# A change to a kernel

A Trainium2 kernel in Tile. Each change is traced through the code before it is run; then its result is given, and at the end why.

## The inputs

From the reference program:

~~~python
D_MODEL = 1024
BATCH = 1
SEQ = 2048
DEPTH = 2
DEC_BATCH = 8
DEC_SEQ = 16
PAST_LEN = 128
CHUNK = 64
D_PLE = 256
A_HEADS = 8
A_KV_HEADS = 2
A_HEAD_DIM = 64
A_GROUP = A_HEADS // A_KV_HEADS
A_WIDTH = A_HEADS * A_HEAD_DIM
A_KV_WIDTH = A_KV_HEADS * A_HEAD_DIM
WINDOW = 128
WINDOW_CHUNKS = WINDOW // CHUNK
ROT_DIM = A_HEAD_DIM // 4
ROPE_THETA = 500000.0
B_HEADS = 4
B_KEY_DIM = 64
B_VAL_DIM = 128
B_QK_WIDTH = B_HEADS * B_KEY_DIM
B_WIDTH = B_HEADS * B_VAL_DIM
GATE_RANK = 16
GATE_TAU = 16.0
GLA_BLOCK = 16
D_MIX = A_WIDTH + B_WIDTH
IN_SPLITS = (A_WIDTH, A_KV_WIDTH, A_KV_WIDTH, A_WIDTH, B_QK_WIDTH, B_QK_WIDTH, B_WIDTH, B_WIDTH, GATE_RANK)
IN_COLS = sum(IN_SPLITS)
NEG_INF = -1e30
kernel_name = "hymba_swa_sink_gla_streaming_step"
_drawn_inputs = setup_inputs
def setup_inputs(seed: int = 0) -> dict:
    key = jax.random.key(seed)
    ks = jax.random.split(key, 20)
    f32 = jnp.float32
    nrm = lambda k, shape, s: jax.random.normal(k, shape, f32) * s
    swa_rows = min(WINDOW, PAST_LEN)
    return {
        "x_prompt": nrm(ks[0], (BATCH, SEQ, D_MODEL), 1.0),
        "x_sample": nrm(ks[1], (DEC_BATCH, DEC_SEQ, D_MODEL), 1.0),
        "cache_k": nrm(ks[2], (DEPTH, DEC_BATCH, swa_rows, A_KV_HEADS, A_HEAD_DIM), 1.0),
        "cache_v": nrm(ks[3], (DEPTH, DEC_BATCH, swa_rows, A_KV_HEADS, A_HEAD_DIM), 1.0),
        "state_gla": nrm(ks[4], (DEPTH, DEC_BATCH, B_HEADS, B_KEY_DIM, B_VAL_DIM), 0.5),
        "p_prompt": nrm(ks[5], (DEPTH, BATCH, SEQ, D_PLE), 1.0),
        "p_sample": nrm(ks[6], (DEPTH, DEC_BATCH, DEC_SEQ, D_PLE), 1.0),
        "norm_g": 1.0 + nrm(ks[7], (DEPTH, D_MODEL), 0.02),
        "w_in": nrm(ks[8], (DEPTH, D_MODEL, IN_COLS), D_MODEL ** -0.5),
        "q_norm_g": 1.0 + nrm(ks[9], (DEPTH, A_HEAD_DIM), 0.02),
        "k_norm_g": 1.0 + nrm(ks[10], (DEPTH, A_HEAD_DIM), 0.02),
        "sinks": nrm(ks[11], (DEPTH, A_HEADS), 0.5),
        "w_gate_up": nrm(ks[12], (DEPTH, GATE_RANK, B_QK_WIDTH), GATE_RANK ** -0.5),
        "b_gate": nrm(ks[13], (DEPTH, B_QK_WIDTH), 0.1),
        "gla_norm_g": 1.0 + nrm(ks[14], (DEPTH, B_VAL_DIM), 0.02),
        "w_out": nrm(ks[15], (DEPTH, D_MIX, D_MODEL), D_MIX ** -0.5),
        "pe_norm_g": 1.0 + nrm(ks[16], (DEPTH, D_MODEL), 0.02),
        "w_pe": nrm(ks[17], (DEPTH, D_PLE, D_MODEL), D_PLE ** -0.5),
        "w_pg": nrm(ks[18], (DEPTH, D_MODEL, D_MODEL), D_MODEL ** -0.5),
    }
def setup_inputs(seed=0):
    import zlib
    import numpy as np
    out = dict(_drawn_inputs(seed))
    spreads = {}
    factors = {'q_norm_g': 33.356, 'sinks': 200.0, 'gla_norm_g': 5.758, 'pe_norm_g': 48.473}
    for name, (base, spread) in spreads.items():
        noise = np.random.default_rng([zlib.crc32(name.encode()), seed]).standard_normal(out[name].shape)
        drawn = base * np.exp(spread * noise) if base else spread * noise
        out[name] = __import__('jax').numpy.asarray(drawn.astype(out[name].dtype))
    for name, factor in factors.items():
        out[name] = (out[name] * factor).astype(out[name].dtype)
    return out
~~~

## The kernel

This version passes the check below. Parts that the changes do not touch are left out, as marked.

~~~python
from collections import deque
from contextlib import ExitStack
import concourse.bass as bass
import concourse.tile as tile
from concourse import mybir
from concourse._compat import with_exitstack
F32 = mybir.dt.float32
F32R = mybir.dt.float32r
U8 = mybir.dt.uint8
ACTF = mybir.ActivationFunctionType
ALU = mybir.AluOpType
AX = mybir.AxisListType
DEPTH = 2
TT = 128
NT = 17
NP = 16
KD = 8
GROUPS = [[0, 1, 2], [3, 4, 5, 6], [7, 8, 9, 10], [11, 12, 13], [14, 15, 16]]
GC = (0, 2)
Z = dict(pga=1, pqk=1, pvb=2, pgb=3, po=2, pG=2, pgb0=2, lanes=2, keepk=2, keepq=0, tga=2, wo=0, y1=1, y2=1, y3=2, ya=1, yb=1,
         raw=4, hx=3, glaord=0, vbe=1, pgm=0, po0=6, wah=0, th=3, e=2, po2=1)
GMAX = 512
EPS = 1e-6
IN_BLOCKS = [("kv", 272), ("q0", 256), ("q1", 256), ("ga0", 256), ("ga1", 256), ("qb", 256), ("kb", 256),
             ("vb0", 256), ("vb1", 256), ("gb0", 256), ("gb1", 256)]
IN_OFF = {}
_o = 0
for _n, _w in IN_BLOCKS:
    IN_OFF[_n] = (_o, _w)
    _o += 8 * _w
IN_TOT = _o
V_NG, V_PG, V_BG, V_GG, V_GQ, V_GK, V_SP, V_SS = 0, 8, 16, 18, 19, 83, 147, 151
V_TOT = 153
C_ID, C_COS, C_SIN, C_OH = 0, 128, 128 + NT * 16, 128 + 2 * NT * 16
C_TOT = C_OH + 8
def subs_of(n):
    return [(0, n)]
@with_exitstack
def hybrid_step(ctx: ExitStack, tc: tile.TileContext, a: dict, o: dict):
    nc = tc.nc
    V, A, G, PE, SP = nc.vector, nc.scalar, nc.gpsimd, nc.tensor, nc.sync
    const = ctx.enter_context(tc.tile_pool(name="const", bufs=1))
    xt_p = ctx.enter_context(tc.tile_pool(name="xt", bufs=1))
    w_p = ctx.enter_context(tc.tile_pool(name="w", bufs=2))
    dram = ctx.enter_context(tc.tile_pool(name="dram", bufs=1, space=bass.MemoryType.DRAM))
    ps_m = ctx.enter_context(tc.tile_pool(name="ps_m", bufs=2, space=bass.MemoryType.PSUM))
    ps_s = ctx.enter_context(tc.tile_pool(name="ps_s", bufs=2, space=bass.MemoryType.PSUM))
    ps_t = ctx.enter_context(tc.tile_pool(name="ps_t", bufs=2, space=bass.MemoryType.PSUM))
    ps_o = ctx.enter_context(tc.tile_pool(name="ps_o", bufs=2, space=bass.MemoryType.PSUM))
    cst = const.tile([128, C_TOT], F32, name="cst")
    vec = const.tile([128, DEPTH, V_TOT], F32, name="vec")
    wgu = const.tile([96, DEPTH, 256], F32R, name="wgu")
    ab3 = [const.tile([128, 96], F32, name=f"ab{i}") for i in range(3)]
    mk = const.tile([128, 2, 128], U8, name="mk")
    ones_r = const.tile([128, 128], F32R, name="ones_r")
    epst = const.tile([128, 1], F32, name="epst")
    onet = const.tile([128, 1], F32, name="onet")
    mhalf = const.tile([128, 8], F32, name="mhalf")
    at_sb = [const.tile([128, 4, 128], F32, name=f"at{i}") for i in range(2)]
    kc = const.tile([128, 128], F32, name="kc")
    vc = const.tile([128, 128], F32, name="vc")
    ident = cst[:, C_ID:C_ID + 128]
    vb_p = ctx.enter_context(tc.tile_pool(name="vbp", bufs=1))
    hbuf = dram.tile([128, KD, NT * TT], F32, name="hbuf")
    def cos_of(t):
        return cst[:, C_COS + 16 * t:C_COS + 16 * t + 16]
    def sin_of(t):
        return cst[:, C_SIN + 16 * t:C_SIN + 16 * t + 16]
    def ptt(out, in0, in1, op1, eng=None):
        (eng or G).tensor_tensor(out=out, in0=in0, in1=in1, op=op1)
    def pm(n=512):
        return ps_m.tile([128, n], F32, tag="mm", name="mm")
    rot = [0]
    def pw(n=512):
        rot[0] += 1
        p, tg = ((ps_m, "mm"), (ps_s, "s"), (ps_m, "mm"), (ps_o, "o"), (ps_s, "s"), (ps_o, "o"))[rot[0] % 6]
        return p.tile([128, n], F32, tag=tg, name="pw")
    def po2(shape):
        return [ps_o.tile(shape, F32, tag="o", name="o") for _ in range(2)]
    def ps2(shape):
        return [ps_s.tile(shape, F32, tag="s", name="s") for _ in range(2)]
    def pt(shape):
        return ps_t.tile(shape, F32, tag="t", name="t")
# ... lines 84 to 104 left out
    raws = {}
    st = dict(dma=0, split=0, blk=0)
    RAW = Z["raw"]
    def w_dma(upto):
        while st["dma"] < min(upto, len(pieces)):
            bi, k0, src, wd = pieces[st["dma"]]
            r = w_p.tile([128, 2, wd], F32, tag="raw", name="raw", bufs=RAW)
            SP.dma_start(out=r, in_=src)
            raws[st["dma"]] = r
            st["dma"] += 1
    def w_split(n=1):
        for _ in range(n):
# ... lines 117 to 121 left out
            if bi not in wtiles:
                K = plan[bi][3]
                wtiles[bi] = w_p.tile([128, 2, K, wd], F32R, tag="w" if K == 8 else "we", name="w", bufs=2)
            w = wtiles[bi]
            r = raws.pop(i)
            A.activation(out=w[:, 0, k0:k0 + 2, :], in_=r, func=ACTF.Copy)
            ptt(w[:, 1, k0:k0 + 2, :], r, w[:, 0, k0:k0 + 2, :], ALU.subtract, V)
            st["split"] += 1
            w_dma(i + 1 + RAW)
    def w_get(l, gi, nm):
        bi = st["blk"]
        assert plan[bi][:3] == (l, gi, nm), (plan[bi][:3], l, gi, nm)
        while st["split"] <= last_piece[bi]:
            w_split()
        st["blk"] += 1
        return wtiles.pop(bi)
    def w_ahead(nblocks, frac):
        b0 = st["blk"]
        b1 = min(b0 + nblocks, len(plan)) - 1
        if b0 >= len(plan):
            return
        tgt = first_piece[b0] + -(-int(frac * 100) * (last_piece[b1] + 1 - first_piece[b0]) // 100)
        while st["split"] < min(tgt, last_piece[b1] + 1):
            w_split()
    bg = deque()
    act = deque()
    def pump(n=1):
        for _ in range(n):
            while len(act) < Z["lanes"] and bg:
                act.append(bg.popleft())
            if not act:
                return
            g = act.popleft()
            try:
                next(g)
                act.append(g)
            except StopIteration:
                pass
    def run(g):
        while True:
            try:
                next(g)
            except StopIteration as e:
                return e.value
    def drain():
        while bg or act:
            pump()
    def mean_square(pool, acc, n):
        ah = pool.tile([128, 2, GMAX], F32R, tag="ah", name="ah", bufs=1)
        A.activation(out=ah[:, 0, :n], in_=acc[:, :n], func=ACTF.Copy)
        ptt(ah[:, 1, :n], acc[:, :n], ah[:, 0, :n], ALU.subtract, V)
        yield
        yield
        ps = pt([128, n])
        PE.matmul(out=ps, lhsT=ones_r, rhs=ah[:, 0, :n], start=True, stop=False)
        PE.matmul(out=ps, lhsT=ones_r, rhs=ah[:, 1, :n], start=False, stop=True)
        return ps
    def rstd_rows(ps, y, r, n):
        A.activation(out=y[:, :n], in_=ps, func=ACTF.Ln, bias=epst)
        A.activation(out=y[:, :n], in_=y[:, :n], func=ACTF.Exp, scale=-0.5)
        V.tensor_tensor(out=r[:, :n], in0=y[:, :n], in1=y[:, :n], op=ALU.mult)
        V.scalar_tensor_tensor(out=r[:, :n], in0=ps, scalar=EPS, in1=r[:, :n], op0=ALU.add, op1=ALU.mult)
        V.tensor_scalar(out=r[:, :n], in0=r[:, :n], scalar1=-0.5, scalar2=1.5, op0=ALU.mult, op1=ALU.add)
        V.tensor_tensor(out=r[:, :n], in0=r[:, :n], in1=y[:, :n], op=ALU.mult)
    def rstd_cols(pool, ps, n):
        nt = n // TT
        pd = pool.tile([128, GMAX // TT, TT], F32, tag="pd", name="pd", bufs=1)
        V.tensor_tensor(out=pd[:, :nt], in0=ps.rearrange("p (t i) -> p t i", i=TT),
                        in1=ident.unsqueeze(1).to_broadcast([128, nt, TT]), op=ALU.mult)
        c = const.tile([128, 6, 4], F32, tag="cols", name="cols", bufs=2)
        V.tensor_reduce(out=c[:, 5, :nt], in_=pd[:, :nt], axis=AX.X, op=ALU.add)
        G.tensor_scalar(out=c[:, 5, :nt], in0=c[:, 5, :nt], scalar1=EPS, scalar2=None, op0=ALU.add)
        G.tensor_tensor(out=c[:, 0, :nt], in0=c[:, 5, :nt], in1=mhalf[:, :nt], op=ALU.pow)
        G.tensor_scalar(out=c[:, 1, :nt], in0=c[:, 0, :nt], scalar1=0.5, scalar2=None, op0=ALU.mult)
        G.tensor_scalar(out=c[:, 2, :nt], in0=c[:, 5, :nt], scalar1=EPS, scalar2=None, op0=ALU.mult)
        G.tensor_scalar(out=c[:, 3, :nt], in0=c[:, 5, :nt], scalar1=4.0 / 128, scalar2=None, op0=ALU.mult)
        G.tensor_scalar(out=c[:, 4, :nt], in0=c[:, 5, :nt], scalar1=4 * EPS, scalar2=None, op0=ALU.mult)
        return c
    def xt_tiles(s):
        return [xt_p.tile([128, 4, 2, GMAX], F32R, tag=f"{s}{i}", name=f"{s}{i}") for i in range(2)]
    def acc_square(pool, acc, src, n, first, eng=None):
        if first:
            A.activation(out=acc[:, :n], in_=src, func=ACTF.Square)
        else:
            s = pool.tile([128, GMAX], F32, tag="sq", name="sq", bufs=2)
            A.activation(out=s[:, :n], in_=src, func=ACTF.Square)
            ptt(acc[:, :n], s[:, :n], acc[:, :n], ALU.add, eng)
    def prep_x(pool, l, gi, slot, out, whole=False):
        n = len(GROUPS[gi]) * TT
        t0 = GROUPS[gi][0] * TT
        src = a["h"] if l == 0 else hbuf
        acc = pool.tile([128, GMAX], F32, tag="xacc", name="xacc", bufs=1)
        if whole:
            full = pool.tile([128, KD, n], F32, tag="hfull", name="hfull", bufs=1)
            for k in range(0, KD, 2):
                (SP, A, SP, A)[k // 2].dma_start(out=full[:, k:k + 2, :], in_=src[:, k:k + 2, t0:t0 + n])
        def load(k):
            if whole:
                return full[:, k, :]
            t = pool.tile([128, GMAX], F32, tag="hx", name="hx", bufs=Z["hx"])
            SP.dma_start(out=t[:, :n], in_=src[:, k, t0:t0 + n])
            return t
        q = [load(k) for k in range(3)]
        yield
        xt = xt_tiles(slot)
        for k in range(KD):
            t = q.pop(0)
            g = vec[:, l, V_NG + k:V_NG + k + 1]
            h = xt[k // 4][:, k % 4, 0, :n]
            A.activation(out=h, in_=t[:, :n], func=ACTF.Copy, scale=g)
            V.scalar_tensor_tensor(out=xt[k // 4][:, k % 4, 1, :n], in0=t[:, :n], scalar=g, in1=h,
                                   op0=ALU.mult, op1=ALU.subtract)
            acc_square(pool, acc, t[:, :n], n, k == 0, V if whole else G)
            if k + 3 < KD:
                q.append(load(k + 3))
            yield
        ps = yield from mean_square(pool, acc, n)
        cols = rstd_cols(pool, ps, n)
        rb = vb_p.tile([128, GMAX], F32, tag="vb", name="rb", bufs=1)
        y = pool.tile([128, GMAX], F32, tag="pd", name="nyx", bufs=1)
        rstd_rows(ps, y, rb, n)
        out += [xt, cols, rb]
    def mm3(out, sides):
        last = len(sides) - 1
        for i, (sh, sl, mh, ml) in enumerate(sides):
            PE.matmul(out=out, lhsT=sh, rhs=mh, start=(i == 0), stop=False)
            PE.matmul(out=out, lhsT=sh, rhs=ml, start=False, stop=False)
            PE.matmul(out=out, lhsT=sl, rhs=mh, start=False, stop=(i == last))
    def unit_b(xt, w, ti, c0, cn, ps_=None):
        ps = (ps_ or pm)(cn)
        s = slice(ti * TT, ti * TT + TT)
        mm3(ps, [(xt[k // 4][:, k % 4, 0, s], xt[k // 4][:, k % 4, 1, s], w[:, 0, k, c0:c0 + cn], w[:, 1, k, c0:c0 + cn])
                 for k in range(KD)])
        return ps
    def unit_a(xt, w, m, s0, sn, ps_=None):
        ps = (ps_ or pm)(sn)
        c = slice(m * 128, m * 128 + 128)
        mm3(ps, [(w[:, 0, k, c], w[:, 1, k, c], xt[k // 4][:, k % 4, 0, s0:s0 + sn], xt[k // 4][:, k % 4, 1, s0:s0 + sn])
                 for k in range(KD)])
        return ps
    def phase_in(l, gi, ip, xn, mslot, S_in):
        tiles = GROUPS[gi]
        nt = len(tiles)
        n = nt * TT
        subs = subs_of(n)
        kT = ip.tile([128, 5, 128], F32, tag="kT", name="kT", bufs=1)
        vT = ip.tile([128, 5, 128], F32, tag="vT", name="vT", bufs=1)
        bs = ip.tile([128, 4, 2, 128], F32, tag="bs", name="bs", bufs=1)
        qkb = ip.tile([128, 2, 4, 2, 128], F32, tag="qkb", name="qkb", bufs=1)
        xt, cols, rb = xn
        abT = ip.tile([96, GMAX], F32R, tag="ga_t", name="abT", bufs=Z["th"])
        qs = xt_p.tile([128, 2, 4, 512], F32, tag=f"{mslot}1", name="qs")
        qT = qs[:, 0]
        sga = qs[:, 1].rearrange("p t c -> p (t c)").rearrange("p (j n) -> p j n", j=4)
        mix0 = xt_p.tile([128, 4, 2, GMAX], F32R, tag=f"{mslot}0", name="mix0")
        mixes = [mix0, None]
        if gi > 0:
            G.tensor_copy(kT[:, 0, :], kc)
            G.tensor_copy(vT[:, 0, :], vc)
        def is_sample(t):
            return t == NP
        def qk_norm(ps, nh, g, ti, y=None):
            t = tiles[ti]
            w = nh * 64
            sq = ip.tile([128, 256], F32, tag="qsq", name="qsq", bufs=1)
            A.activation(out=sq[:, :w], in_=ps[:, :w], func=ACTF.Square)
            rs = ip.tile([128, 4], F32, tag="qrs", name="qrs", bufs=2)
# ... lines 289 to 292 left out
            if y is None:
                y = ip.tile([128, 4, 64], F32, tag="qy", name="qy", bufs=4)
# ... lines 295 to 297 left out
            rt = ip.tile([128, 2, 4, 16], F32, tag="qrt", name="qrt", bufs=2)
# ... lines 299 to 305 left out
        late = deque()
        def tick(keep=Z["keepk"]):
            while len(late) > keep:
                late.popleft()()
        w = w_get(l, gi, "kv")
        if l == 0 and gi == 0:
            kvs = [pw(272) for _ in tiles]
            for k in range(KD):
                for ti in range(nt):
                    s = slice(ti * TT, ti * TT + TT)
                    xh, xl = xt[k // 4][:, k % 4, 0, s], xt[k // 4][:, k % 4, 1, s]
                    PE.matmul(out=kvs[ti], lhsT=xh, rhs=w[:, 0, k], start=(k == 0), stop=False)
                    PE.matmul(out=kvs[ti], lhsT=xh, rhs=w[:, 1, k], start=False, stop=False)
                    PE.matmul(out=kvs[ti], lhsT=xl, rhs=w[:, 0, k], start=False, stop=(k == KD - 1))
        for ti, t in enumerate(tiles):
            w_ahead(1, (ti + 1 + Z["wo"]) / nt)
            ps = kvs[ti] if l == 0 and gi == 0 else unit_b(xt, w, ti, 0, 272, pw)
            y = qk_norm(ps, 2, vec[:, l, V_GK:V_GK + 64], ti)
            r = cols[:, 0, ti:ti + 1]
            A.activation(out=vT[:, ti + 1, :], in_=ps[:, 128:256], func=ACTF.Copy, scale=r)
            ab = ab3[ti % 3]
            for c in (0, 64):
                A.activation(out=ab[:, c:c + 16].bitcast(F32R), in_=ps[:, 256:272], func=ACTF.Copy, scale=r)
            V.scalar_tensor_tensor(out=ab[:, 32:48], in0=ps[:, 256:272], scalar=r, in1=ab[:, 0:16],
                                   op0=ALU.mult, op1=ALU.subtract)
            def fin(ti=ti, t=t, y=y, ab=ab):
                p = pt([128, 2, 128])
                PE.transpose(out=p[:, 0, :], in_=y[:, 0:2, :].rearrange("p h d -> p (h d)"), identity=ident)
                PE.transpose(out=p[0:96, 1, :], in_=ab, identity=ident)
                A.activation(out=kT[:, ti + 1, :], in_=p[:, 0, :], func=ACTF.Copy)
                V.tensor_copy(abT[:, ti * TT:ti * TT + TT], p[0:96, 1, :])
                if t == NP - 1:
                    SP.dma_start(out=o["kp"][l], in_=y[:, 0:2, :].rearrange("p h d -> p (h d)"))
                    SP.dma_start(out=o["vp"][l], in_=vT[:, ti + 1, :])
                if is_sample(t):
                    SP.dma_start(out=o["ks"][l], in_=y[:, 0:2, :].rearrange("p h d -> p (h d)"))
                    SP.dma_start(out=o["vs"][l], in_=vT[:, ti + 1, :])
            late.append(fin)
            tick()
        for b in range(2):
            w = w_get(l, gi, f"q{b}")
            yq = ip.tile([128, 4, 4, 64], F32, tag="E", name="yq", bufs=2)
            for ti, t in enumerate(tiles):
                w_ahead(1, (ti + 1 + Z["wo"]) / nt)
                ps = unit_b(xt, w, ti, 0, 256, pw)
                y = qk_norm(ps, 4, vec[:, l, V_GQ:V_GQ + 64], ti, yq[:, ti])
                def fin(ti=ti, t=t, y=y, b=b):
                    p = pt([128, 2, 128])
                    for j in range(2):
                        PE.transpose(out=p[:, j, :], in_=y[:, 2 * j:2 * j + 2, :].rearrange("p h d -> p (h d)"), identity=ident)
                    C = 8 if is_sample(t) else 2
                    A.activation(out=qT[:, ti].rearrange("p (c j i) -> p j c i", c=C, j=4)[:, 2 * b:2 * b + 2],
                                 in_=p.rearrange("p j (c i) -> p j c i", c=C), func=ACTF.Copy)
                late.append(fin)
                tick(nt + Z["keepq"])
                if b == GC[0] and ti == min(GC[1], nt - 1):
                    late.append(lambda: gate_chain(l, ip, nt, n, subs, abT, bs, tiles))
        while len(late) > nt + Z["keepq"]:
            late.popleft()()
        if tiles[-1] < NP - 1:
            G.tensor_copy(kc, kT[:, nt, :])
            G.tensor_copy(vc, vT[:, nt, :])
        done = dict(attn=0, ga=False, S=S_in, g2={})
        def softmax(ps_list, P, sink4, wd_of, nco):
            mx = ip.tile([128, 4], F32, tag="mx", name="mx", bufs=2)
            nm = ip.tile([128, 4], F32, tag="nm", name="nm", bufs=2)
            den = ip.tile([128, 2, 4], F32, tag="den", name="den", bufs=2)
            for i, ps in enumerate(ps_list):
                if wd_of is None:
                    V.tensor_reduce(out=mx[:, 2 * i:2 * i + 2], in_=ps, axis=AX.X, op=ALU.max)
                else:
                    for c in range(2):
                        V.tensor_reduce(out=mx[:, 2 * i + c:2 * i + c + 1], in_=ps[:, c, :wd_of[c]], axis=AX.X, op=ALU.max)
# ... lines 379 to 383 left out
            for i, ps in enumerate(ps_list):
                for c in range(2):
                    e = 2 * i + c
                    wd = ps.shape[2] if wd_of is None else wd_of[c]
                    p0 = 0 if wd_of is None else 128 - 64 * c
                    A.activation(out=P[:, e, p0:p0 + wd], in_=ps[:, c, :wd], func=ACTF.Exp, scale=0.125,
                                 bias=nm[:, e:e + 1], accum_out=den[:, 0, e:e + 1])
            A.activation(out=den[:, 1], in_=den[:, 1], func=ACTF.Exp)
            V.tensor_tensor(out=den[:, 0], in0=den[:, 0], in1=den[:, 1], op=ALU.add)
            V.reciprocal(out=den[:, 0], in_=den[:, 0])
            for e in range(4):
                wd = P.shape[2] if wd_of is None else wd_of[e % 2]
                p0 = 0 if wd_of is None else 128 - 64 * (e % 2)
                V.tensor_scalar(out=P[:, e, p0:p0 + wd], in0=P[:, e, p0:p0 + wd], scalar1=den[:, 0, e:e + 1], scalar2=0.5,
                                op0=ALU.mult, op1=ALU.mult)
        def gate_mix(ot, ti, C):
            tmp = ip.tile([128, 4, 128], F32, tag="ga_t", name="ga_t", bufs=Z["th"])
            s = slice(ti * TT, ti * TT + TT)
            tv = tmp.rearrange("p j (c i) -> p j c i", c=C)
            sv = sga[:, :, s].rearrange("p j (c i) -> p j c i", c=C)
            n_ = C // len(ot)
            for i, x in enumerate(ot):
                c = slice(i * n_, i * n_ + n_)
                V.tensor_tensor(out=tv[:, :, c], in0=x.rearrange("p (c j i) -> p j c i", c=n_, j=4), in1=sv[:, :, c], op=ALU.mult)
            A.activation(out=mix0[:, :, 0, s], in_=tmp, func=ACTF.Copy)
            ptt(mix0[:, :, 1, s], tmp, mix0[:, :, 0, s], ALU.subtract)
        def attn_prompt(ti):
            t = tiles[ti]
            first = t == 0
            ptf = ip.tile([128, 2, 2, 256], F32, tag="ptf", name="ptf", bufs=2)
            pth = ip.tile([128, 2, 256], F32, tag="pth", name="pth", bufs=2)
            kk = kT.rearrange("p s c -> p (s c)")
            for hp in range(2):
                P = ip.tile([128, 4, 192], F32, tag="P", name="P", bufs=2)
                lst = [ps_s.tile([128, 2, 192], F32, tag="s", name="s") for g in range(2)]
# ... lines 419 to 427 left out
                sink = vec[:, l, V_SP + hp:V_SP + 4:2].unsqueeze(2).to_broadcast([128, 2, 2])
                softmax(lst, P, sink, [64, 128] if first else None, 4)
                for _ in range(Z["ya"]):
                    yield
                pf = pt([128, 2, 2, 128])
                ph = pt([128, 2, 128])
                for g in range(2):
                    Pc = P[:, 2 * g:2 * g + 2, :].rearrange("p c k -> p (c k)")
                    if not first:
                        PE.transpose(out=pf[:, 0, g, :], in_=Pc[:, 0:128], identity=ident)
                    PE.transpose(out=pf[:, 1, g, :], in_=Pc[:, 256:384], identity=ident)
                    m = 64 if first else 128
                    PE.transpose(out=ph[0:m, g, :], in_=Pc[:, 128:128 + m], identity=ident)
                h = slice(hp * 128, hp * 128 + 128)
                if first:
                    A.activation(out=ptf[:, 1, :, h], in_=pf[:, 1], func=ACTF.Copy)
                else:
                    A.activation(out=ptf[:, :, :, h].rearrange("p c g r -> p (c g) r"), in_=pf.rearrange("p c g r -> p (c g) r"), func=ACTF.Copy)
                hs = slice(0, 64) if first else slice(0, 128)
                V.tensor_copy(pth[hs, :, h], ph[hs])
                for _ in range(Z["yb"]):
                    yield
            while not done["ga"]:
                yield
            ot = po2([128, 256])
            for c in range(2):
                fs = ti + c
                hf = ti + 1 - c
                full = not (first and c == 0)
                half = not (first and c == 1)
                hr = slice(c * 64, c * 64 + 64)
                for g in range(2):
                    gs = slice(g * 64, g * 64 + 64)
                    if full:
                        PE.matmul(out=ot[c][gs], lhsT=vT[:, fs, gs], rhs=ptf[:, c, g], start=True, stop=not half)
                for g in range(2):
                    gs = slice(g * 64, g * 64 + 64)
                    if half:
                        PE.matmul(out=ot[c][gs], lhsT=vT[hr, hf, gs], rhs=pth[hr, g], start=not full, stop=True)
            gate_mix(ot, ti, 2)
            done["attn"] += 1
        def attn_sample(ti):
            ckT = ip.tile([128, 8, 128], F32, tag="E", name="ckT", bufs=2)
            cv = ip.tile([128, 8, 128], F32, tag="E", name="cv", bufs=2)
            vo = [ip.tile([16, 4, 128], F32, tag="sgb", name=f"vo{i}", bufs=2) for i in range(2)]
# ... lines 473 to 478 left out
            ptfs = ip.tile([128, 2, 512], F32, tag="ptf", name="ptf", bufs=2)
            ptfs = [ptfs[:, 0], ptfs[:, 1]]
            for g in range(2):
                gs = slice(g * 64, g * 64 + 64)
                P = ip.tile([128, 4, 192], F32, tag="P", name="P", bufs=2)[:, :, 0:144]
                lst = []
                for i in range(2):
                    ps = ps_s.tile([128, 2, 144], F32, tag="s", name="s")
# ... lines 487 to 504 left out
                pto = ip.tile([16, 512], F32, tag="on", name="pto", bufs=2)
# ... lines 506 to 524 left out
        def silu2(out, ps, n_, half):
            th = ip.tile([128, 512], F32, tag="ga_t", name="th", bufs=Z["th"])
            A.activation(out=th[:, :n_], in_=ps, func=ACTF.Tanh, scale=half)
            V.scalar_tensor_tensor(out=out, in0=th[:, :n_], scalar=1.0, in1=ps, op0=ALU.add, op1=ALU.mult)
# ... lines 529 to 556 left out
        def gla_exps(ti):
# ... lines 558 to 560 left out
            if sample:
                E = ip.tile([128, 3, 2, 128], F32, tag="P", name="Es", bufs=2)
            else:
                E = ip.tile([128, 6, 2, 128], F32, tag="E", name="E", bufs=2)
                ar = E[:, 1:5]
            def v4(x, q):
                return x.rearrange("p h (q i) -> p (h q) i", q=q)
            if sample:
# ... lines 569 to 573 left out
                dec = ip.tile([128, 2, 8], F32, tag="dec8", name="dec8", bufs=1)
# ... lines 575 to 594 left out
            dec = ip.tile([128, 2, 1], F32, tag="dec", name="dec", bufs=2)
# ... lines 596 to 606 left out
        def gla_scores(ti, E):
# ... lines 608 to 619 left out
            if sample:
                at = ip.tile([128, 4, 128], F32, tag="P", name="ats", bufs=2)
                G.memset(at, 0.0)
                m = mk[:, 1]
            else:
                at = at_sb[ti % 2]
                m = mk[:, 0]
# ... lines 627 to 630 left out
            for hp in range(2):
                PE.transpose(out=pk[:, hp * 128:hp * 128 + 128], in_=E[:, 2 if sample else 4, hp, :], identity=ident)
            ke = ip.tile([128, 256], F32, tag="ke", name="ke", bufs=2)
            A.activation(out=ke, in_=pk, func=ACTF.Copy)
            return at, ke
        def gla_norm_gate(po, sgb, ti):
            ss = ip.tile([128, 4], F32, tag="gss", name="gss", bufs=2)
            gq = ip.tile([128, 128], F32, tag="gsq", name="gsq", bufs=1)
            for h in range(4):
                A.activation(out=gq, in_=po[h % 2][:, h // 2, :], func=ACTF.Square, accum_out=ss[:, h:h + 1])
            G.tensor_scalar(out=ss, in0=ss, scalar1=cols[:, 3, ti:ti + 1], scalar2=cols[:, 4, ti:ti + 1],
                            op0=ALU.mult, op1=ALU.add)
            G.tensor_tensor(out=ss, in0=ss, in1=mhalf[:, 0:4], op=ALU.pow)
            on = ip.tile([128, 4, 128], F32, tag="on", name="on", bufs=2)
            for h in range(4):
                V.scalar_tensor_tensor(out=on[:, h, :], in0=po[h % 2][:, h // 2, :], scalar=ss[:, h:h + 1],
                                       in1=sgb[:, h * 128:h * 128 + 128], op0=ALU.mult, op1=ALU.mult)
            return on
        def gla_out(on, ti):
            if mixes[1] is None:
                assert done["attn"] == nt
                mixes[1] = xt_p.tile([128, 4, 2, GMAX], F32R, tag=f"{mslot}1", name="mix1")
            s = slice(ti * TT, ti * TT + TT)
            p = pt([128, 4, 128])
            for h in range(4):
                PE.transpose(out=p[:, h, :], in_=on[:, h, :], identity=ident)
            gg = vec[:, l, V_GG:V_GG + 1]
            A.activation(out=mixes[1][:, :, 0, s], in_=p, func=ACTF.Copy, scale=gg)
            V.scalar_tensor_tensor(out=mixes[1][:, :, 1, s], in0=p, scalar=gg, in1=mixes[1][:, :, 0, s],
                                   op0=ALU.mult, op1=ALU.subtract)
        def gla_prompt(ti, sgb):
            E, dec, at, ke = done["g2"].pop(ti)
            S = done["S"]
            vt = vb[:, ti]
            po = po2([128, 2, 128])
            for h in range(4):
                hp, hs = h // 2, slice((h % 2) * 64, (h % 2) * 64 + 64)
                PE.matmul(out=po[h % 2][:, hp, :], lhsT=at[:, h, :], rhs=vt[:, h * 128:h * 128 + 128], start=True, stop=False)
                PE.matmul(out=po[h % 2][:, hp, :], lhsT=E[hs, 5, hp, :], rhs=S[hs, hp, :], start=False, stop=True)
            pu = pt([128, 2, 128])
            for h in range(4):
# ... lines 672 to 674 left out
            S2 = const.tile([128, 2, 128], F32, tag="S", name="S", bufs=2)
# ... lines 676 to 679 left out
            if tiles[ti] == NP - 1:
                SP.dma_start(out=o["sp"][l], in_=S2)
            for _ in range(Z["y2"]):
                yield
            on = gla_norm_gate(po, sgb, ti)
            for _ in range(Z["y3"]):
                yield
            gla_out(on, ti)
        def gla_sample(ti, sgb):
            E, dec, at, ke = done["g2"].pop(ti)
            vt = vb[:, ti]
            po = po2([128, 2, 128])
            pT = ps2([128, 2, 128])
            s0 = []
            def load(b):
                x = ip.tile([128, 2, 128], F32, tag="qy", name="s0", bufs=4)
                SP.dma_start(out=x, in_=a["s0"][l, b])
                return x
            q = [load(0), load(1)]
            for b in range(8):
# ... lines 700 to 704 left out
                km = ip.tile([128, 256], F32, tag="qsq", name="km", bufs=1)
# ... lines 706 to 711 left out
                sn = ip.tile([128, 2, 128], F32, tag="pth", name="sn", bufs=2)
# ... lines 713 to 716 left out
                if b + 2 < 8:
                    q.append(load(b + 2))
                yield
            oT = ip.tile([128, 4, 128], F32, tag="ga_t", name="ga_t", bufs=Z["th"])
            ov = oT.rearrange("p (hp e) t -> p e hp t", e=2)
            for e in range(2):
                A.activation(out=ov[:, e], in_=pT[e], func=ACTF.Copy)
            for h in range(4):
                hp = h // 2
                PE.matmul(out=po[h % 2][:, hp, :], lhsT=at[:, h, :], rhs=vt[:, h * 128:h * 128 + 128], start=True, stop=False)
                PE.matmul(out=po[h % 2][:, hp, :], lhsT=oT[:, h, :], rhs=ident, start=False, stop=True)
            for _ in range(Z["y2"]):
                yield
            on = gla_norm_gate(po, sgb, ti)
            for _ in range(Z["y3"]):
                yield
            gla_out(on, ti)
        def gla(ti, sgb):
            E, dec = gla_exps(ti)
            for _ in range(Z["y1"]):
                yield
            at, ke = gla_scores(ti, E)
            done["g2"][ti] = (E, dec, at, ke)
            yield
            while sgb[ti] is None:
                yield
            yield from (gla_sample if is_sample(tiles[ti]) else gla_prompt)(ti, sgb[ti])
        vb = vb_p.tile([128, 4, 512], F32, tag="vb", name="vb", bufs=1)
        for b in range(2):
            w = w_get(l, gi, f"vb{b}")
            for ti in range(nt):
                w_ahead(1, (ti + 1 + Z["wo"]) / nt)
                ps = unit_b(xt, w, ti, 0, 256)
                r = cols[:, 0, ti:ti + 1]
                if ti % 2 < Z["vbe"] :
                    A.activation(out=vb[:, ti, b * 256:b * 256 + 256], in_=ps, func=ACTF.Copy, scale=r)
                else:
                    V.tensor_scalar(out=vb[:, ti, b * 256:b * 256 + 256], in0=ps, scalar1=r, scalar2=None, op0=ALU.mult)
                pump(Z["pvb"])
        drain()
        order = list(range(nt))
# ... lines 758 to 760 left out
        for ti in order:
            bg.append(gla(ti, sgbs))
        pump(Z["pgb0"])
        w0, w1 = w_get(l, gi, "gb0"), w_get(l, gi, "gb1")
        for ti in order:
            sgb = ip.tile([128, 512], F32, tag="sgb", name="sgb", bufs=2)
            for b, w in enumerate((w0, w1)):
                ps = unit_b(xt, w, ti, 0, 256)
                silu2(sgb[:, b * 256:b * 256 + 256], ps, 256, cols[:, 1, ti:ti + 1])
                if b == 1:
                    sgbs[ti] = sgb
                pump(Z["pgb"])
        drain()
        return mixes, done["S"]
    def gate_chain(l, ip, nt, n, subs, abT, bs, tiles):
        for hp in range(2):
            for s0, sn in subs:
# ... lines 778 to 780 left out
                e = ip.tile([128, 512], F32, tag="ga_t", name="ze", bufs=Z["th"])
                mz = ip.tile([128, 512], F32, tag="ga_t", name="zm", bufs=Z["th"])
                A.activation(out=e[:, :sn], in_=ps, func=ACTF.Abs, bias=bgt)
                V.tensor_scalar(out=mz[:, :sn], in0=ps, scalar1=bgt, scalar2=0.0, op0=ALU.add, op1=ALU.min)
                A.activation(out=e[:, :sn], in_=e[:, :sn], func=ACTF.Exp, scale=-1.0)
                A.activation(out=e[:, :sn], in_=e[:, :sn], func=ACTF.Ln, bias=onet)
                for ti in range(s0 // TT, (s0 + sn) // TT):
                    step = 16 if tiles[ti] == NP else TT
                    for u in range(ti * TT, ti * TT + TT, step):
                        V.tensor_tensor_scan(out=bs[:, ti, hp, u - ti * TT:u - ti * TT + step], data0=mz[:, u - s0:u - s0 + step],
                                             data1=e[:, u - s0:u - s0 + step], initial=0.0, op0=ALU.add, op1=ALU.subtract)
    def phase_out(l, gi, gp, mixes, xslot, nxt):
# ... lines 793 to 795 left out
        subs = subs_of(n)
        src = a["h"] if l == 0 else hbuf
        dst = o["y"] if l == DEPTH - 1 else hbuf
        hst = gp.tile([128, KD, GMAX], F32, tag="hst", name="hst", bufs=1)
        acc = gp.tile([128, GMAX], F32, tag="acc", name="acc", bufs=1)
        pr = gp.tile([128, 2, GMAX], F32, tag="pr", name="pr", bufs=1)
        phl = gp.tile([128, 2, 2, GMAX], F32R, tag="phl", name="phl", bufs=1)
        SP.dma_start(out=pr[:, :, :n], in_=a["p"][l, :, :, t0:t0 + n])
        def load(m):
            t = gp.tile([128, GMAX], F32, tag="hl", name="hl", bufs=3)
            SP.dma_start(out=t[:, :n], in_=src[:, m, t0:t0 + n])
            return t
        q = [load(0), load(1)]
        A.activation(out=phl[:, 0, :, :n], in_=pr[:, :, :n], func=ACTF.Copy, scale=0.5)
        V.scalar_tensor_tensor(out=phl[:, 1, :, :n], in0=pr[:, :, :n], scalar=0.5, in1=phl[:, 0, :, :n],
                               op0=ALU.mult, op1=ALU.subtract)
        xt = xt_tiles(xslot)
        nx = []
        if nxt is not None:
            px = prep_x(gp, nxt[0], nxt[1], nxt[2], nx)
        for b in range(4):
            w = w_get(l, gi, f"o{b}")
            for m in range(2):
                mt = 2 * b + m
                ht = q.pop(0)
                if mt + 2 < KD:
                    q.append(load(mt + 2))
                w_ahead(1, (m + 1 + Z["wah"]) / 2)
                for si, (s0, sn) in enumerate(subs):
                    ps = unit_a(mixes, w, m, s0, sn, pw)
                    V.tensor_tensor(out=hst[:, mt, s0:s0 + sn], in0=ps, in1=ht[:, s0:s0 + sn], op=ALU.add)
                gk = vec[:, l, V_PG + mt:V_PG + mt + 1]
                xh = xt[mt // 4][:, mt % 4, 0, :n]
                A.activation(out=xh, in_=hst[:, mt, :n], func=ACTF.Copy, scale=gk)
                V.scalar_tensor_tensor(out=xt[mt // 4][:, mt % 4, 1, :n], in0=hst[:, mt, :n], scalar=gk, in1=xh,
                                       op0=ALU.mult, op1=ALU.subtract)
                acc_square(gp, acc, hst[:, mt, :n], n, mt == 0)
                if mt == Z["po0"] and nxt is not None:
                    next(px)
        ng = mean_square(gp, acc, n)
        next(ng)
        if nxt is not None:
            bg.append(px)
        r = None
        units = deque()
        def evac(mt, pe, ps):
            th = gp.tile([128, 512], F32, tag="gth", name="gth", bufs=2)
            ot = gp.tile([128, GMAX], F32, tag="ot", name="ot", bufs=2)
            V.tensor_tensor(out=th[:, :n], in0=ps, in1=r[:, :n], op=ALU.mult)
            A.activation(out=th[:, :n], in_=th[:, :n], func=ACTF.Tanh, scale=0.5)
            V.scalar_tensor_tensor(out=th[:, :n], in0=th[:, :n], scalar=1.0, in1=pe, op0=ALU.add, op1=ALU.mult)
            ptt(ot[:, :n], th[:, :n], hst[:, mt, :n], ALU.add)
            SP.dma_start(out=dst[:, mt, t0:t0 + n], in_=ot[:, :n])
        for b in range(4):
            w = w_get(l, gi, f"g{b}")
            we = w_get(l, gi, f"e{b}")
            for m in range(2):
                mt = 2 * b + m
                c = slice(m * 128, m * 128 + 128)
                w_ahead(1 if b == 3 else 2, (m + 1) / 2)
                for si, (s0, sn) in enumerate(subs):
                    pe = pw(sn)
                    mm3(pe, [(we[:, 0, k, c], we[:, 1, k, c], phl[:, 0, k, s0:s0 + sn], phl[:, 1, k, s0:s0 + sn])
                             for k in range(2)])
                    if mt == 1:
                        r = gp.tile([128, GMAX], F32, tag="nr", name="nr", bufs=1)
                        rstd_rows(run(ng), gp.tile([128, GMAX], F32, tag="ny", name="ny", bufs=1), r, n)
                    ps = unit_a(xt, w, m, s0, sn, pw)
                units.append((mt, pe, ps))
                while r is not None and units:
                    evac(*units.popleft())
                pump((0 if mt == 0 else 2))
        drain()
        return nx
    G.memset(epst, EPS)
    G.memset(onet, 1.0)
    G.memset(mhalf, -0.5)
    for t in at_sb + ab3:
        G.memset(t, 0.0)
    nx = []
    seq = [(l, gi) for l in range(DEPTH) for gi in range(len(GROUPS))]
    slots = "AB"
    with tc.tile_pool(name="p0", bufs=1, reuse_waits="tile") as pp:
        SP.dma_start(out=vec, in_=a["vec"])
        ones_f = pp.tile([128, 128], F32, name="ones_f")
        G.memset(ones_f, 1.0 / 1024)
        V.tensor_copy(ones_r, ones_f)
        px = prep_x(pp, 0, 0, "A", nx, True)
        next(px)
        w_dma(RAW)
        SP.dma_start(out=cst, in_=a["cst"])
        wg = pp.tile([96, DEPTH, 256], F32, name="wg")
        G.memset(wg, 0.0)
        for p0 in (0, 32, 64):
            SP.dma_start(out=wg[p0:p0 + 16], in_=a["wgu"])
        for i, _ in enumerate(px):
            if i % 2 and st["split"] <= last_piece[0]:
                w_split()
        mkf = pp.tile([128, 2, 128], F32, name="mkf")
        SP.dma_start(out=mkf, in_=a["mk"])
        V.tensor_copy(mk, mkf)
        A.activation(out=wgu, in_=wg, func=ACTF.Copy)
        V.tensor_tensor(out=wgu[64:96], in0=wg[64:96], in1=wgu[64:96], op=ALU.subtract)
    xt = nx
    S = None
    for i, (l, gi) in enumerate(seq):
        xs, ms = slots[i % 2], slots[1 - i % 2]
        if gi == 0:
            S = const.tile([128, 2, 128], F32, tag="S", name="S", bufs=2)
            G.memset(S, 0.0)
        with tc.tile_pool(name=f"ip{i}", bufs=1, reuse_waits="tile") as ip:
            mixes, S = phase_in(l, gi, ip, xt, ms, S)
        nxt = None
        if i + 1 < len(seq):
            nxt = (*seq[i + 1], ms)
        with tc.tile_pool(name=f"gp{i}", bufs=1, reuse_waits="tile") as gp:
            xt = phase_out(l, gi, gp, mixes, xs, nxt)
def _prepare(inputs):
# ... lines 914 to 917 left out
    def fm(x):
        return c(x.reshape(x.shape[0], -1, 128).transpose(2, 1, 0))
# ... lines 920 to 922 left out
    sp = np.cumsum([512, 128, 128, 512, 256, 256, 512, 512, 16])
    st_ = dict(zip(("q", "k", "v", "ga", "qb", "kb", "vb", "gb", "ab"), [0] + list(sp[:-1])))
    def rng(nm, a0, n):
        return list(range(st_[nm] + a0, st_[nm] + a0 + n))
    def pair(nm, j):
        return rng(nm, 64 * j, 64) + rng(nm, 64 * (4 + j), 64)
# ... lines 929 to 945 left out
    def blk(w):
        K = w.shape[1] // 128
        return c(w.reshape(DEPTH, K, 128, 4, 256).transpose(0, 2, 3, 1, 4))
# ... lines 949 to 952 left out
    for l in range(DEPTH):
# ... lines 954 to 960 left out
        for gg in range(2):
# ... lines 962 to 964 left out
            vec[:, l, V_SS + gg] = np.tile(np.repeat(s[4 * gg:4 * gg + 4], 16), 2)
# ... lines 966 to 969 left out
    pos = np.concatenate([np.arange(2048), np.tile(128 + np.arange(16), 8)]).astype(f)
# ... lines 971 to 985 left out
    s0 = g["state_gla"].reshape(DEPTH, 8, 2, 128, 128).transpose(0, 1, 3, 2, 4)
    return dict(h=h, p=p, w_in=w_in, w_out=w_out, w_pg=w_pg, w_pe=w_pe, wgu=wgu, vec=vec, cst=cst, mk=mk,
                ckT=c(ck), cv=c(cv), s0=c(s0))
_OUTS = dict(y=(128, 8, 2176), kp=(DEPTH, 128, 128), vp=(DEPTH, 128, 128), sp=(DEPTH, 128, 2, 128),
             ks=(DEPTH, 128, 128), vs=(DEPTH, 128, 128), ss=(DEPTH, 8, 128, 2, 128))
def kernel(**inputs):
    import numpy as _np
    import concourse.bacc as _bacc
    import concourse.tile as _tile
    from concourse import mybir as _mybir
    from concourse.bass_utils import run_bass_kernel_spmd as _run
    nc = _bacc.Bacc("TRN2", target_bir_lowering=False, num_devices=1)
    arrays, ins, outs = {}, {}, {}
    for name, x in _prepare(inputs).items():
        arrays[f"in_{name}_dram"] = x
        ins[name] = nc.dram_tensor(f"in_{name}_dram", x.shape, _mybir.dt.from_np(x.dtype), kind="ExternalInput").ap()
    for name, shape in _OUTS.items():
        outs[name] = nc.dram_tensor(f"out_{name}_dram", shape, _mybir.dt.float32, kind="ExternalOutput").ap()
    with _tile.TileContext(nc) as tc:
        hybrid_step(tc, ins, outs)
    r = _run(nc, [arrays], core_ids=[0])
    got = {name: r.results[0][f"out_{name}_dram"] for name in _OUTS}
# ... lines 1008 to 1020 left out
~~~

## The check

Each version is built for the chip and then run in the instruction-level simulator with its race detector on. The run must end, and the outputs must be finite and agree with the reference within bounds. A version can fail by a data race, a semaphore race, a deadlock, NaN or inf, wrong values, a read of memory that it has not written, or a refusal by the build. The simulator fills memory that was never written with NaN and refuses most reads of bytes that still belong to an earlier tile. Tile gives a tile its slot at its first write; tiles of one tag take their slots in the order in which the code first writes them, while other ready work may be reordered; a deadlock over slots is found when the kernel is built.

## Change 1, to the kernel above

~~~diff
--- before.py
+++ after.py
@@ -17,7 +17,7 @@
 KD = 8
 GROUPS = [[0, 1, 2], [3, 4, 5, 6], [7, 8, 9, 10], [11, 12, 13], [14, 15, 16]]
 GC = (0, 2)
-Z = dict(pga=1, pqk=1, pvb=2, pgb=3, po=2, pG=2, pgb0=2, lanes=2, keepk=2, keepq=0, tga=2, wo=0, y1=1, y2=1, y3=2, ya=1, yb=1,
+Z = dict(pga=1, pqk=1, pvb=2, pgb=3, po=2, pG=2, pgb0=2, lanes=3, keepk=2, keepq=0, tga=2, wo=0, y1=1, y2=1, y3=2, ya=1, yb=1,
          raw=4, hx=3, glaord=0, vbe=1, pgm=0, po0=6, wah=0, th=3, e=2, po2=1)
 GMAX = 512
 EPS = 1e-6
@@ -864,7 +864,7 @@
                 units.append((mt, pe, ps))
                 while r is not None and units:
                     evac(*units.popleft())
-                pump((0 if mt == 0 else 2))
+                pump(Z["pG"])
         drain()
         return nx
     G.memset(epst, EPS)
~~~

### Trace

1. Hunk 1 sets `lanes=3` (was 2). It is read only in `pump`, so up to three generators interleave. Tags touched include P, ptf, pth, E, dec, ke, qy, on, the PSUM tags "s", "t", "o", and the constants `at_sb`. Hunk 2 turns `pump((0 if mt == 0 else 2))` into `pump(Z["pG"])`, which is 2 at every mt. It touches `prep_x` of the next group: hx, xt of slot ms, xacc, sq, ah.

2. Hunk 2, trip mt=0. `px` was advanced once at mt==6 of the o loop, which loaded three hx tiles. The two new pumps run k=0 and k=1, writing `xt_tiles(slot)` with slot ms, the tags of `mixes`. Does that overwrite mixes too early? Every `unit_a(mixes, ...)` stands in the o loop, already issued, so the slot's release waits only for earlier readers. That closes.

3. Tag "ah" has bufs=1 and is shared by `ng` and `px`. `ng` writes it at `next(ng)` and reads it in `run(ng)` at mt=1, before that trip's pump. `px` does k=0,1 at mt 0, k=2,3 at mt 1, k=4,5 at mt 2, k=6,7 at mt 3, and asks for ah only at mt=4. The order is right. hx keeps three live: one is popped and used, then one is loaded. `rb` takes tag "vb" after the last reader of vb. Only one generator is in bg there, so lanes does not matter. Hunk 2 is harmless.

4. Hunk 1 in the GLA part, group 0 of layer 0, tiles [0,1,2], nt=3. `drain()` leaves act empty, then `bg.append(gla(ti, sgbs))` puts in g0, g1, g2. `pump(Z["pgb0"])` is pump(2). The first fill takes all three: act = g0,g1,g2. Run g0: `gla_exps(0)` writes E0, then the y1 yield. Run g1: E1. act = g2,g0,g1.

5. Main loop ti=0, b=0: `pump(Z["pgb"])` is pump(3). g2: `gla_exps(2)` asks for E2 of tag "E", bufs=2. g0: `gla_scores(0)`, at = `at_sb[0]`, and ke0. g1: scores with `at_sb[1]`, ke1. Next b=1: sgbs[0] is set, then pump(3): g2 resumes first and runs `gla_scores(2)`, then g0 enters `gla_prompt(0)`, then g1 waits on sgb[1].

6. Can E2 get a slot? E0 and E1 hold both. E0 is released after its last reader, `PE.matmul(out=po[h % 2][:, hp, :], lhsT=E[hs, 5, hp, :], ...)` in `gla_prompt(0)`. Those matmuls are later in the code but could be scheduled ahead, if nothing they need depends on E2.

7. Do they need something from E2? `gla_scores(2)` takes `at = at_sb[ti % 2]`, 2 % 2 = 0, the same constant tile as tile 0. The fill (lines 627-630) is left out, but the function returns at as tile 2's scores, and `at_sb` is otherwise only zeroed once. That fill stands before `gla_prompt(0)`'s `lhsT=at[:, h, :]`, so tile 0's matmul reads after tile 2's fill. The fill needs scores made from E2. The E-operand matmul of each head accumulates on top of that at matmul in the same po region, start=True then start=False, so it follows it.

8. The cycle: E2's first write waits for E0's release; that waits for the E[hs,5] matmul; that waits for the at matmul; that waits for at_sb[0]'s second fill; that waits for E2. Under the old two lanes g2 started only once g0 had ended, so the parity of `at_sb` and the two E slots held.

9. ke has bufs=2 as well: ke2, copied in `gla_scores(2)`, needs ke0 released, and dec has two buffers likewise. Their readers in `gla_prompt` are left out, so no more is claimed.

10. Attention has the same shape if three `attn_prompt` generators are queued together (lines 529-556 are left out). ptf has bufs=2 and each generator holds its ptf until its PV matmuls. The third one's copy into ptf would wait while its `pf` and `ph` fill both "t" slots, which attn 0's hp=1 transposes need. That would be a second cycle, and an earlier one, not confirmed by printed lines.

11. If the slots did not block, tile 0 would multiply tile 2's scores and the result would be wrong; but the code order never gets past slot allocation. The cycle in steps 6 to 8 does not depend on timing, since the yields fix the code order. Forecast: the build's scheduler finds no instruction able to proceed and reports a deadlock, with wrong values from `at_sb` second.

Verdict before the run: it deadlocks (chance of passing: 3 in 100).

### Result

The version deadlocked.

~~~text
DeadlockException: Deadlock detected!
Tile E_1534 (needed by I-1544, InstActivation from kernel.py::594) is waiting for a slot of tag 'E' (without tag= or offset=, a tile's tag is its name) of pool 'ip0' (bufs=2); all of that tag's slots are held by E_1446, E_1467.
Tile ptf_912 (needed by I-1070, InstActivation from kernel.py::445) is waiting for a slot of tag 'ptf' (without tag= or offset=, a tile's tag is its name) of pool 'ip0' (bufs=2); all of that tag's slots are held by ptf_779, ptf_847.
Tile pth_913 (needed by I-1071, InstTensorCopy from kernel.py::447) is waiting for a slot of tag 'pth' (without tag= or offset=, a tile's tag is its name) of pool 'ip0' (bufs=2); all of that tag's slots are held by pth_780, pth_848.
Tile t_1252 (needed by I-1254, InstMatmult from kernel.py::438) is waiting for a slot of tag 't' (without tag= or offset=, a tile's tag is its name) of pool 'ps_t' (bufs=2); all of that tag's slots are held by t_1062, t_1063.
Tile P_1196 (needed by I-1211, InstActivation from kernel.py::389) is waiting for a slot of tag 'P' (without tag= or offset=, a tile's tag is its name) of pool 'ip0' (bufs=2); all of that tag's slots are held by P_1106, P_1170.
Tile s_1555 (needed by I-1557, InstMatmult from kernel.py::612) is waiting for a slot of tag 's' (without tag= or offset=, a tile's tag is its name) of pool 'ps_s' (bufs=2); all of that tag's slots are held by s_1197, s_1198.
Tile w_1904 (needed by I-1905, InstActivation from kernel.py::127) is waiting for a slot of tag 'w' (without tag= or offset=, a tile's tag is its name) of pool 'w' (bufs=2); all of that tag's slots are held by w_1321, w_1488.
Tile raw_1907 (needed by I-1908, InstDMACopy from kernel.py::112) is waiting for a slot of tag 'raw' (without tag= or offset=, a tile's tag is its name) of pool 'w' (bufs=4); all of that tag's slots are held by raw_1491, raw_1495, raw_1499, raw_1503.
[cut]
~~~

## Why change 1 failed

Another version passed the same check. Against the failing version (the hunks that bear on the fault; 3 others are left out):

~~~diff
--- before.py
+++ after.py
@@ -17,8 +17,8 @@
 KD = 8
 GROUPS = [[0, 1, 2], [3, 4, 5, 6], [7, 8, 9, 10], [11, 12, 13], [14, 15, 16]]
 GC = (0, 2)
-Z = dict(pga=1, pqk=1, pvb=2, pgb=3, po=2, pG=2, pgb0=2, lanes=3, keepk=2, keepq=0, tga=2, wo=0, y1=1, y2=1, y3=2, ya=1, yb=1,
-         raw=4, hx=3, glaord=0, vbe=1, pgm=0, po0=6, wah=0, th=3, e=2, po2=1)
+Z = dict(yp=1, ym=5, pga=1, pqk=1, pvb=2, pgb=3, po=2, pG=2, pgb0=2, lanes=2, keepk=2, keepq=0, tga=2, wo=0, y1=1, y2=1, y3=2, ya=1, yb=1,
+         raw=4, hx=4, glaord=0, vbe=1, pgm=0, po0=6, wah=0, th=3, e=2, po2=1)
 GMAX = 512
 EPS = 1e-6
 IN_BLOCKS = [("kv", 272), ("q0", 256), ("q1", 256), ("ga0", 256), ("ga1", 256), ("qb", 256), ("kb", 256),
~~~

`lanes=3` lets `pump` interleave three attention generators in group 0, while `ptf`, `pth` and PSUM tag `t` have `bufs=2`. Each generator holds its `ptf` and `pth` until its `ot[c]` matmuls, which come after both `hp` passes.

The waiting writes pin the pair. I-1070 is the `ptf` copy of the not-`first` branch. It must write ptf_912, the third tile of its tag, while ptf_779 and ptf_847 hold the slots. Its source `pf` and the source `ph` of the copy into pth_913 are very likely t_1062 and t_1063, which fill tag `t`. I-1254 is `PE.transpose(out=pf[:, 1, g, :], ...)` and is the first write of t_1252. Only with `first` true is the transpose before it skipped, so it is tile 0's transpose, likely of `hp` 1.

The cycle is then: ptf_912 waits for tile 0's `ot` matmuls, these need t_1252, t_1252 waits for t_1062 and t_1063, and these wait for the copies into ptf_912 and pth_913. The lines on P, s, w and raw are likely consequences. E_1534 may be a second cycle or follow from the first; the message does not separate them.

The rule comes from the check's text, the code and the message: tiles of one tag take slots in code order, and two slots cannot serve three open holders when neither of the first two can be released without work that waits for the third's write.

The repair's `lanes=2` cures it. A third generator starts only after one has ended, which also protected these lines in the passing kernel.

On a chip. The build stops while the instructions are being ordered, so no program exists and nothing reaches a chip.

The trace in hindsight. Step 10 reached the fault that the message pins, down to `ptf`, the two "t" slots and tile 0's transposes. The closing steps rested the forecast on the E cycle of steps 6 to 8 instead. Both come from `lanes=3`.

Step 10 left the queueing to unseen lines; the result settles that doubt. Steps 7 and 8 rest on the left-out fill of `at_sb`. E_1534 waiting on E_1446 and E_1467 agrees with step 6, but no run shows that cycle alone.

The second fault, tile 2 overwriting `at_sb[0]` before tile 0's read, was not run. With `lanes=2` the passing version does not have it. The printed lines of the deadlock message name no tile of the tags hx, xacc, sq or ah, which agrees with steps 2 and 3 on hunk 2; the printed part of the repair does not show whether `pump(Z["pG"])` was kept.

To carry over. When a change raises how many generators run interleaved, compare the new count with the `bufs` of each tag, PSUM tags included, that a generator holds across a yield, and with any `% 2` choice of constant tiles. Start with the first phase in code order that queues as many generators as the new limit.
